# A change to a kernel

A Trainium2 kernel in raw Bass. Each change is traced through the code before it is run; then its result is given, and at the end why.

## The inputs

From the reference program:

~~~python
D_MODEL = 1024
BATCH = 1
SEQ = 512
DEPTH = 1
EPS = 1e-6
ROPE_THETA = 500000.0
ROT_FRAC = 4
GLA_HEADS = 4
GLA_DK = 64
GLA_DV = 128
GLA_GATE_RANK = 16
GLA_TAU = 16.0
GLA_CHUNK = 64
DSA_HEADS = 8
DSA_HD = 64
IDX_HEADS = 8
IDX_DIM = 64
DSA_TOPK_MAX = 256
Q_BLOCK = 128
N_GROUPS = 4
EXPERTS_PER_GROUP = 8
N_EXPERTS = N_GROUPS * EXPERTS_PER_GROUP
EXPERT_TOPK = 2
D_EXPERT = D_MODEL // 4
N_BRANCHES = 2
N_MOD = 6
GLA_QK = GLA_HEADS * GLA_DK
GLA_V = GLA_HEADS * GLA_DV
DSA_W = DSA_HEADS * DSA_HD
IDX_Q = IDX_HEADS * IDX_DIM
SPLIT_SIZES = (GLA_QK, GLA_QK, GLA_V, GLA_V, GLA_GATE_RANK,
               DSA_W, DSA_W, DSA_W, IDX_Q, IDX_DIM, IDX_HEADS,
               N_BRANCHES * D_MODEL)
D_IN = sum(SPLIT_SIZES)
kernel_name = "hybrid_gla_dsa_hmoe_block"
_drawn_inputs = setup_inputs
def setup_inputs(seed: int = 0) -> dict:
    key = jax.random.key(seed)
    ks = jax.random.split(key, 32)
    D = D_MODEL
    def nrm(k, shape, scale):
        return jax.random.normal(k, shape, jnp.float32) * scale
    def gain(k, n):
        return 1.0 + 0.02 * jax.random.normal(k, (DEPTH, n), jnp.float32)
    return {
        "x": nrm(ks[0], (BATCH, SEQ, D), 1.0),
        "c": nrm(ks[1], (BATCH, D), 1.0),
        "positions": jnp.broadcast_to(jnp.arange(SEQ, dtype=jnp.int32), (BATCH, SEQ)),
        "w_ada": nrm(ks[2], (DEPTH, D, N_MOD * D), 0.2 * D ** -0.5),
        "b_ada": nrm(ks[3], (DEPTH, N_MOD * D), 0.02),
        "g_pre_mix": gain(ks[4], D),
        "g_post_mix": gain(ks[5], D),
        "g_pre_ffn": gain(ks[6], D),
        "g_post_ffn": gain(ks[7], D),
        "w_in": nrm(ks[8], (DEPTH, D, D_IN), D ** -0.5),
        "w_gla_a2": nrm(ks[9], (DEPTH, GLA_GATE_RANK, GLA_QK), GLA_GATE_RANK ** -0.5),
        "b_gla_a": nrm(ks[10], (DEPTH, GLA_QK), 0.1),
        "g_gla_out": gain(ks[11], GLA_DV),
        "g_idx_k": gain(ks[12], IDX_DIM),
        "w_proj_gla": nrm(ks[13], (DEPTH, GLA_V, D), GLA_V ** -0.5),
        "w_proj_dsa": nrm(ks[14], (DEPTH, DSA_W, D), DSA_W ** -0.5),
        "w_out": nrm(ks[15], (DEPTH, D, D), D ** -0.5),
        "w_router_g": nrm(ks[16], (DEPTH, D, N_GROUPS), D ** -0.5),
        "b_router_g": nrm(ks[17], (DEPTH, N_GROUPS), 0.01),
        "w_router_e": nrm(ks[18], (DEPTH, D, N_EXPERTS), D ** -0.5),
        "b_router_e": nrm(ks[19], (DEPTH, N_EXPERTS), 0.01),
        "w_e_gate": nrm(ks[20], (DEPTH, N_EXPERTS, D, D_EXPERT), D ** -0.5),
        "w_e_up": nrm(ks[21], (DEPTH, N_EXPERTS, D, D_EXPERT), D ** -0.5),
        "w_e_down": nrm(ks[22], (DEPTH, N_EXPERTS, D_EXPERT, D), D_EXPERT ** -0.5),
    }
def setup_inputs(seed=0):
    import zlib
    import numpy as np
    out = dict(_drawn_inputs(seed))
    spreads = {}
    factors = {'g_pre_mix': 4.93,
     'g_post_mix': 8.0,
     'g_pre_ffn': 2.994,
     'g_post_ffn': 8.0,
     'b_gla_a': 5.221,
     'g_gla_out': 7.908,
     'g_idx_k': 6.909,
     'b_router_g': 5.991,
     'b_router_e': 5.545}
    for name, (base, spread) in spreads.items():
        noise = np.random.default_rng([zlib.crc32(name.encode()), seed]).standard_normal(out[name].shape)
        drawn = base * np.exp(spread * noise) if base else spread * noise
        out[name] = __import__('jax').numpy.asarray(drawn.astype(out[name].dtype))
    for name, factor in factors.items():
        out[name] = (out[name] * factor).astype(out[name].dtype)
    return out
~~~

## The kernel

This version passes the check below. Parts that the changes do not touch are left out, as marked.

~~~python
from contextlib import ExitStack
import numpy as np
import concourse.bass as bass
from concourse import mybir
ALU = mybir.AluOpType
ACT = mybir.ActivationFunctionType
F32 = mybir.dt.float32
F32R = mybir.dt.float32r
BF16 = mybir.dt.bfloat16
I32 = mybir.dt.int32
U32 = mybir.dt.uint32
AX = mybir.AxisListType
P = 128
D = 1024
SEQ = 512
TT = SEQ // P
KD = D // P
EPS = 1e-6
GLA_H, GLA_DK, GLA_DV, RANK = 4, 64, 128, 16
TAU = 16.0
HEADS, HD = 8, 64
TOPK = min(256, SEQ // 4)
ROT = HD // 4
# ... lines 24 to 28 left out
PAIRS = HEADS // 2
# ... lines 30 to 37 left out
TAKEN = -3e38
# ... lines 39 to 41 left out
NOV = 16
NOVP = NOV // 2
NPALL = NPAIR + NOVP
# ... lines 45 to 52 stand in the diff
GLA_AT = 8
WELEM = 3 * D * DE // P
class Bank:
    def __init__(self, full, free):
        self.full, self.free, self.at = full, free, {}
# ... lines 58 to 61 left out
def layer(nc, x, c, positions, w_ada, b_ada, g_pre_mix, g_post_mix, g_pre_ffn, g_post_ffn, w_in,
          w_gla_a2, b_gla_a, g_gla_out, g_idx_k, w_proj_gla, w_proj_dsa, w_out, w_router_g,
          b_router_g, w_router_e, b_router_e, w_e_gate, w_e_up, w_e_down, out):
# ... lines 65 to 77 left out
    with ExitStack() as ctx:
        place = {}
        def sb(name, shape, dt=F32):
            place[name] = (nc.sbuf_base + 31) // 32 * 32
            return ctx.enter_context(nc.sbuf_tensor(name, shape, dt))
        def rounded(name, n):
            return nc.alloc_sbuf_tensor_at(name + "_r", [P, n], F32R, offset=place[name])
        def sem(name):
            return ctx.enter_context(nc.semaphore(name))
# ... lines 87 to 92 left out
        qT = sb("qT", [P, PAIRS, SEQ])
        kv = sb("kv", [P, 4096])
        hT = kv[:, :].rearrange("p (k n) -> p k n", k=KD)
        kT = kv[:, 0:2048].rearrange("p (c n) -> p c n", c=PAIRS)
# ... lines 97 to 100 left out
        gqk = sb("gqk", [P, 4, SEQ])
        relu = gqk[:, :, :].rearrange("p (b h) n -> p b h n", b=2)
        gvs = sb("gvs", [P, 4096])
        gv = gvs[:, 0:2048].rearrange("p (t n) -> p t n", t=TT)
        gs = gvs[:, 2048:4096].rearrange("p (t n) -> p t n", t=TT)
        mk_mem = sb("mk_mem", [P, TT * SEQ])
        mask = mk_mem[:, 0:(TT - 1) * SEQ].rearrange("p (t n) -> p t n", n=SEQ)
# ... lines 108 to 123 left out
        prob = stage_mem.rearrange("p (b h n) -> p b h n", b=2, h=2)
        probT = sig_mem[:, 2048:4096].rearrange("p (b h n) -> p b h n", b=2, h=2)
        gla_mem = sb("gla_mem", [P, 3072])
        bT = gla_mem[:, 0:1024].rearrange("p (r n) -> p r n", r=2)
        scT = gla_mem[:, 1024:1536].rearrange("p (h n) -> p h n", h=4)
        kN = gla_mem[:, 1536:1792]
        state = gla_mem[:, 1792:2048].rearrange("p (r n) -> p r n", r=2)
        oan = gla_mem[:, 2048:2560]
        gmb = gla_mem[:, 1024:2048]
        gfb = gla_mem[:, 2048:3072]
# ... lines 134 to 137 left out
        ident = sb("ident", [P, P])
        ones = sb("ones", [P, P])
        ones_b = sb("ones_b", [P, P], BF16)
# ... lines 141 to 151 stand in the diff
        c32 = sb("c32", [P, KD, 32])
        scale1 = sb("scale1", [P, KD])
        scale2 = sb("scale2", [P, KD])
# ... lines 155 to 162 left out
        st = sb("st", [P, 64])
        wi = sb("wi", [P, TT, 8])
        m8 = sb("m8", [P, 8])
        sm = sb("sm", [P, 2, 8])
# ... lines 167 to 170 left out
        mask_f = mask[:, :, :].rearrange("p a n -> p (a n)")
# ... lines 172 to 193 left out
        arena_r, gvs_r, gqk_r, qT_r, kv_r, qs_r, mk_r, sig_r, gla_r = (rounded(name, n) for name, n in (
            ("arena", 4 * WELEM), ("gvs", 4096), ("gqk", 2048), ("qT", 2048), ("kv", 4096), ("qs_mem", 4096), ("mk_mem", TT * SEQ), ("sig_mem", 4096), ("gla_mem", 3072)))
# ... lines 196 to 211 left out
        in_units = [("in", O_GG), ("in", O_GV), ("in", O_BG), ("in", O_BG + D)]
        hi_units, lo_units = ((0,), (1, 2), (3,), ()), ((), (0,), (1,), (2, 3))
# ... lines 214 to 238 left out
        shift_b = gla_mem[:, 2048:3072].rearrange("p (k n) -> p k n", k=KD)
# ... lines 240 to 251 left out
        names = ["A0", "A1", "S0", "S1", "T0", "T1", "O", "G"]
        ps, bank = {}, {}
# ... lines 254 to 257 left out
        ld_vec, ld_rows, ld_pos = (sem(n) for n in ("ld_vec", "ld_rows", "ld_pos"))
# ... lines 259 to 262 left out
        vT_ready, rowb_ready, c_ready = sem("vT_ready"), sem("rowb_ready"), sem("c_ready")
# ... lines 264 to 269 left out
        qiT_ready, kiT_ready, qT_ready, kT_ready, val_ready = (sem(n) for n in ("qiT_ready", "kiT_ready", "qT_ready", "kT_ready", "val_ready"))
        gaT_ready, z_in, zexp_ready, b_ready = (sem(n) for n in ("gaT_ready", "z_in", "zexp_ready", "b_ready"))
# ... lines 272 to 278 stand in the diff
        sig_ready, mix_ready = sem("sig_ready"), sem("mix_ready")
        mixT_ready = [sem("mixT_act"), sem("mixT_dve")]
# ... lines 281 to 309 left out
        sum_banks = ((("T0", NPAIR), ("T1", NPAIR)), (("S1", None), ("G", NPAIR // 2)), (("O", NPAIR), ("S0", NPAIR // 2)), (("A0", NPAIR), ("A1", NPAIR)))
# ... lines 311 to 324 left out
        def filled(eng, turn, name=None):
            name = name or where[turn]
            eng.wait_ge(bank[name].full, bank[name].at[turn] + 1)
            return ps[name], bank[name].free
        @block.tensor
        def _(pe):
# ... lines 331 to 336 left out
            def take_next(kind, turn):
                name = f"{kind}{flip[kind] % 2}"
                flip[kind] += 1
# ... lines 340 to 352 stand in the diff
                    if k == 0:
                        pe.wait_ge(xn_ready, tt + 1)
                    last = nc.tensor.transpose(t[:, tt * P:(tt + 1) * P], x_in[:, tt, k * P:(k + 1) * P], ident[:, :])
# ... lines 356 to 372 left out
            def ada_sum(grp):
# ... lines 374 to 376 left out
                for j in range(4):
                    last = nc.tensor.matmul(o[32 * j:32 * j + 32, :], ones[:, 0:32], ada_acc[grp - 1][:, j * 512:(j + 1) * 512], start=True, stop=True)
                last.then_inc(bank["O"].full, 1)
            def ada_turn(grp):
                pe.wait_ge(mrow_ready, grp + 1)
                t, full = take_next("T", ("mod", grp))
                for q in range(4):
                    last = nc.tensor.transpose(t[:, q * P:(q + 1) * P], mrow[:, q * P:(q + 1) * P], ident[:, :])
# ... lines 385 to 466 left out
            def index_scores(tq, hp):
# ... lines 468 to 471 left out
                for hh in range(2):
                    s = take(f"S{hh}", ("idx", tq, hp))
                    nc.tensor.matmul(s[:, 0:n], qiT[64 * hh:64 * hh + 64, hp, tq * P:(tq + 1) * P], kiT[64 * hh:64 * hh + 64, 0:n],
                                     start=True, stop=True).then_inc(bank[f"S{hh}"].full, 1)
# ... lines 476 to 479 left out
            for n in WITH_PRODUCT:
# ... lines 481 to 484 left out
                if n in (0, 2):
# ... lines 486 to 489 left out
                    nc.tensor.matmul(z[:, :], a2[:, r * P:(r + 1) * P], gaT[:, :], start=True, stop=True).then_inc(bank["G"].full, 1)
                if n == 0:
                    ada_sum(2)
            def attn_scores(u):
                tq, hp = u // PAIRS, u % PAIRS
# ... lines 495 to 498 left out
                for hh in range(2):
                    s = take(f"S{hh}", ("att", u))
                    nc.tensor.matmul(s[:, 0:n], qT[64 * hh:64 * hh + 64, hp, tq * P:(tq + 1) * P], kT[64 * hh:64 * hh + 64, hp, 0:n],
                                     start=True, stop=True).then_inc(bank[f"S{hh}"].full, 1)
            def attn_turn(u):
                tq = u // PAIRS
# ... lines 505 to 510 left out
            def attn_out(u):
                tq, hp = u // PAIRS, u % PAIRS
# ... lines 513 to 537 left out
            def gla_out(ch):
                pe.wait_ge(sc_ready, 2 * ch + 2)
                pe.wait_ge(gv_ready, ch + 1)
# ... lines 541 to 574 left out
            for u in range(NU + 1):
                ch, odd = (u - GLA_AT) // 2, (u - GLA_AT) % 2
# ... lines 577 to 590 left out
            def gate_rows(dg, tag, names):
                for n, name in enumerate(names):
                    g = take(name, (tag, n))
                    nc.tensor.matmul(g[:, :], ones[:, :], dg[:, n * 512:(n + 1) * 512], start=True, stop=True).then_inc(bank[name].full, 1)
# ... lines 595 to 627 left out
            def router_bias():
# ... lines 629 to 633 left out
                last.then_inc(bank["G"].full, 1)
            def router(tt):
# ... lines 636 to 640 left out
                last.then_inc(bank["G"].full, 1)
# ... lines 642 to 725 left out
            nc.tensor.matmul(g[:, :], ones[:, :], diag_e[:, 512:1024], start=True, stop=True).then_inc(bank["A1"].full, 1)
# ... lines 727 to 803 left out
            with pe.If(n_ov > 0):
                with pe.Fori(0, n_ov) as v:
                    turn_rows(NPAIR + v, 0, NPAIR // 2 - 1 + v)
                    gate_up_product(NPAIR + v, 0, 1, OV_LOADS + v, "G", NPAIR // 2 + v)
# ... lines 808 to 820 left out
            def other_part(tt):
                pe.wait_ge(fss_ready, tt + 1)
                for half, (name, _) in enumerate(sum_banks[tt]):
                    last = nc.tensor.matmul(ps[name][:, :], ident[:, :], yc[:, tt, 0, 512 * half:512 * (half + 1)], start=False, stop=True)
# ... lines 825 to 833 left out
        def _(sp):
# ... lines 835 to 837 left out
            for n, v in enumerate(vecs):
                sp.dma_start(vrows[8 * n:8 * n + 8, :], v[0].rearrange("(k p) -> k p", p=P)).then_inc(ld_vec, 16)
# ... lines 840 to 845 stand in the diff
                    sp.wait_ge(ring_out, {4: 1, 5: 2, 6: 3, 18: 15}.get(n, n - 1))
                dst, s = slot_of(it), ring_in[n % 4]
# ... lines 848 to 938 left out
            with sp.If(n_ov > 0):
                with sp.Fori(0, n_ov) as v:
                    e_a = sp.value_load(ovi[0:1, bass.ds(2 * v, 1)], min_val=0, max_val=NE - 1)
                    e_b = sp.value_load(ovi[0:1, bass.ds(2 * v + 1, 1)], min_val=0, max_val=NE - 1)
                    next_gate_up(1, e_a, e_b, "G", NPAIR // 2 + v)
# ... lines 944 to 957 left out
        def _(pool):
            def step(ins):
                pstep_n[0] += 1
                ins.then_inc(pstep, 1)
# ... lines 962 to 971 stand in the diff
            pool.memset(ones[:, :], 1.0).then_inc(const_ready, 1)
            pool.wait_ge(const_ready, 2)
# ... lines 974 to 976 left out
            step(pool.affine_select(out=upto[:, :], in_=ones[:, :], compare_op=ALU.is_ge, fill=0.0, base=0,
                                    pattern=[[1, P]], channel_multiplier=-1))
            step(pool.memset(causal0[:, :], 0.0))
            step(pool.affine_select(out=causal0[:, :], in_=causal0[:, :], compare_op=ALU.is_ge, fill=HIDE, base=0,
# ... lines 981 to 995 left out
            def rope_stage(n):
# ... lines 997 to 1001 left out
                cs_, sn_, ns_ = (v.unsqueeze(1).broadcast_to([P, HEADS, HALF]) for v in (rope[:, 2, tt, :], rope[:, 3, tt, :], nsin[:, tt, :]))
# ... lines 1003 to 1011 left out
            def gla_exponents(ch):
                if ch:
                    filled(pool, ("o", ch - 1), "G")
                    filled(pool, ("o", ch - 1), "O")
                for r in range(2):
# ... lines 1017 to 1019 left out
                    pool.tensor_tensor(expo[:, r, 0:512].rearrange("p (i s) -> p i s", i=NB), ref.broadcast_to([P, NB, P]),
                                       b.unsqueeze(1).broadcast_to([P, NB, P]), ALU.subtract).then_inc(ex_sub, 1)
                    pool.tensor_tensor(expo[:, r, 512:640].rearrange("p (i t) -> p i t", i=NB), b3, ref.broadcast_to([P, NB, BLK]),
# ... lines 1023 to 1034 stand in the diff
                               shift_n.unsqueeze(2).broadcast_to([P, KD, P]), ALU.mult).then_inc(spread_rows, 1)
            filled(pool, ("out", 1, 0))
            filled(pool, ("out", 1, 1))
            pool.memset(xg[:, :, :], 0.0).then_inc(xg_clear, 1)
            pool.wait_ge(xg_clear, 1)
            pool.tensor_tensor(diag_e.rearrange("p (k n) -> p k n", k=KD), ident[:, :].unsqueeze(1).broadcast_to([P, KD, P]),
                               gatev[:, 1, :].unsqueeze(2).broadcast_to([P, KD, P]), ALU.mult).then_inc(spread_rows, 1)
# ... lines 1042 to 1082 left out
        def _(act):
            scratch = kv[:, 0:D]
            for tt in range(TT):
                act.wait_ge(ld_x[tt], 16)
                nc.scalar.activation(scratch[:, 0:D], x_in[:, tt, :], ACT.Square, accum_out=st[:, tt:tt + 1]).then_inc(ss_ready, 1)
                act.wait_ge(ss_ready, tt + 1)
            act.wait_ge(rs_ready, 1)
            nc.scalar.activation(st[:, 8:12], st[:, 4:8], ACT.Sqrt).then_inc(ss_ready, 1)
            act.wait_ge(vT_ready, 1)
            nc.scalar.activation(cs[:, :], vT[:, 34:42], ACT.Sigmoid).then_inc(c_ready, 1)
            act.wait_ge(sin_in, HALF + 1)
            nc.scalar.activation(rope[:, 3, :, :], rope[:, 0, :, :], ACT.Sin).then_inc(sin_out, 1)
            nc.scalar.activation(rope[:, 2, :, :], rope[:, 0, :, :], ACT.Sin, scale=0.5).then_inc(sin_out, 1)
# ... lines 1096 to 1147 left out
            nc.scalar.activation(st[:, 56:60], st[:, 52:56], ACT.Sqrt).then_inc(lnq_ready, 1)
# ... lines 1149 to 1175 left out
            def rectified(n):
                tq, hp = 1 + n // PAIRS, n % PAIRS
                w = (tq + 1) * P
                for hh in range(2):
# ... lines 1180 to 1182 left out
                    nc.scalar.activation(relu[:, n % 2, hh, 0:w], s[:, 0:w], ACT.Relu, scale=64 ** -0.5).then_inc(relu_ready, 1)
                    act.wait_ge(relu_ready, 2 * n + hh + 1)
                    act.sem_inc(free, 1)
            for n in WITH_PRODUCT:
# ... lines 1187 to 1191 left out
                if n == 5:
                    act.wait_ge(z_in, 1)
                    nc.scalar.activation(zz[:, 1, :, :], zz[:, 1, :, :], ACT.Exp).then_inc(zexp_ready, 1)
                    act.wait_ge(zexp_ready, 1)
                    nc.scalar.activation(zz[:, 2, :, :], zz[:, 1, :, :], ACT.Ln, bias=1.0).then_inc(zexp_ready, 1)
# ... lines 1197 to 1201 left out
            def simple(turn, dst, done, count, **kw):
                a, free = filled(act, turn)
                nc.scalar.activation(dst, a[:, :], kw.get("func", ACT.Copy), scale=kw.get("scale", 1.0)).then_inc(done, 1)
                act.wait_ge(done, count)
                act.sem_inc(free, 1)
            fill = [lambda cb=cb: simple((("in", O_GQ), cb), gqk[:, cb, :], gqk_ready, cb + 1, scale=GLA_DK ** -0.5 if cb < 2 else 1.0) for cb in range(4)]
            fill += [lambda tt=tt: simple((("in", O_GG), tt), gs[:, tt, :], gs_in, tt + 1, func=ACT.Silu) for tt in range(TT)]
            fill += [lambda tt=tt: simple((("in", O_GV), tt), gv[:, tt, :], gv_ready, tt + 1) for tt in range(TT)]
# ... lines 1210 to 1215 left out
            def gla_exp(ch):
                act.wait_ge(ex_in, ch + 1)
                nc.scalar.activation(expo[:, :, 0:640], expo[:, :, 0:640], ACT.Exp, scale=1.0 / TAU).then_inc(ex_exp, 1)
                b = bT[:, :, ch * P:(ch + 1) * P]
                nc.scalar.activation(expo[:, :, 640:768], b, ACT.Exp, scale=1.0 / TAU).then_inc(ex_exp, 1)
                for r in range(2):
                    nc.scalar.activation(expo[:, r, 768:896], b[:, r, :], ACT.Exp, bias=bend[:, r:r + 1], scale=-1.0 / TAU).then_inc(ex_exp, 1)
            gscr = gla_mem[:, 2560:2560 + P]
            def gla_squares(ch):
                for h in range(GLA_H):
                    o, _ = filled(act, ("o", ch), "GO"[h % 2])
# ... lines 1227 to 1232 stand in the diff
                tq, hp = u // PAIRS, u % PAIRS
                n = (tq + 1) * P
                ch, odd = (u - GLA_AT) // 2, (u - GLA_AT) % 2
                if not odd and 0 <= ch < TT:
# ... lines 1237 to 1248 stand in the diff
                    m = (vq + 1) * P
                    t, free = filled(act, ("p", v, 0))
                    if v == 0:
                        act.wait_ge(b_ready, 2 * TT)
                    if v >= 2:
                        filled(act, ("att", v - 2), "O")
# ... lines 1255 to 1260 stand in the diff
                    if q:
                        split_hi(in_units[u // 4], q)
                if fill:
                    fill.pop(0)()
                if u:
                    o, free = filled(act, ("att", v), "O")
# ... lines 1267 to 1269 left out
                if not odd and 0 <= ch < TT:
# ... lines 1271 to 1276 left out
                if u < NU and u % 4 == 0:
                    ring_wait(act, in_units[u // 4])
                    split_hi(in_units[u // 4], 0)
            scratch = gla_mem[:, 0:D]
            act.wait_ge(oa_ready, TT)
            split_hi("g")
            filled(act, ("gm", 0), "G")
# ... lines 1284 to 1309 left out
            def out_squares(tt, n):
                a, _ = filled(act, ("out", tt, n))
                nc.scalar.activation(scratch[:, 0:512], a[:, :], ACT.Square, accum_out=st[:, 29:30] if n else st[:, 56 + tt:57 + tt]).then_inc(rss_ready, 1)
                act.wait_ge(rss_ready, out_order.index((tt, n)) + 1)
            def out_root(tt):
                act.wait_ge(rms_ready, tt + 1)
                nc.scalar.activation(st[:, 31:32], st[:, 30:31], ACT.Sqrt).then_inc(rsq_ready, 1)
            def squares(tt):
# ... lines 1318 to 1320 left out
                nc.scalar.activation(scratch[:, 0:D], x1(tt), ACT.Square, accum_out=st[:, 33:34]).then_inc(xss_ready, 1)
# ... lines 1322 to 1330 left out
            def x1_root(tt):
                act.wait_ge(xms_ready, tt + 1)
                nc.scalar.activation(st[:, 35:36], st[:, 34:35], ACT.Sqrt).then_inc(xsq_ready, 1)
            def store_rows(tt):
# ... lines 1335 to 1337 left out
                nc.scalar.activation(xn2[:, tt % 2, :].rearrange("p (k q) -> p q k", k=KD), x1(tt).rearrange("p (q k) -> p q k", k=KD), ACT.Copy,
                                     scale=st[:, 60 + tt:61 + tt]).then_inc(xn2_ready, 1)
                act.wait_ge(xn2_ready, tt + 1)
                act.dma_start(xn_dram[tt * P:(tt + 1) * P, :], xn2[:, tt % 2, :]).then_inc(xn2_stored[tt % 2], 16)
            def shifted(dst, src, k, done, scale, shift):
                return nc.scalar.activation(dst, src, ACT.Identity, bias=shift[:, k:k + 1], scale=scale[:, k:k + 1]).then_inc(done, 1)
# ... lines 1344 to 1403 left out
            nc.scalar.activation(rt[:, 4, :], rt[:, 3, :], ACT.Exp).then_inc(ge_out, 1)
# ... lines 1405 to 1423 left out
            with act.If(n_ov > 0):
                with act.Fori(0, n_ov) as v:
                    rows_taken(NPAIR + v, 0)
                    gate_silu(NPAIR + v, 0, "G", NPAIR // 2 + v)
# ... lines 1428 to 1430 left out
            def first_choice(tt):
                act.wait_ge(yc_in[tt], 16)
                nc.scalar.activation(yc[:, tt, 0, :], yc[:, tt, 0, :], ACT.Copy, scale=rt[:, 9, tt:tt + 1]).then_inc(fw_ready, 1)
            def square(tt):
                if tt == 0:
                    act.wait_ge(sum_ready, 1)
                    nc.scalar.activation(scratch2, yc[:, tt, 0, :], ACT.Square, accum_out=st[:, tt:tt + 1]).then_inc(fms_ready, 1)
                    return
                act.wait_ge(sum_full, tt + 1)
                for half, (name, _) in enumerate(sum_banks[tt]):
                    n = tt + 20 * half
                    nc.scalar.activation(scratch2[:, 512 * half:512 * (half + 1)], ps[name][:, :], ACT.Square, accum_out=st[:, n:n + 1]).then_inc(fms_ready, 1)
            def rooted(tt):
                act.wait_ge(fsq_in, tt + 1)
                nc.scalar.activation(st[:, 8 + tt:9 + tt], st[:, 4 + tt:5 + tt], ACT.Sqrt).then_inc(fsq_ready, 1)
            nc.scalar.activation(st[:, 44:45], st[:, 34:35], ACT.Sqrt)
# ... lines 1447 to 1456 left out
        def _(dve):
# ... lines 1458 to 1461 left out
                dve.wait_ge(dstep, dn[0])
            V = nc.vector
# ... lines 1464 to 1470 stand in the diff
            step(V.tensor_copy(posf[:, :], posi[:, :]))
            for j in range(HALF):
# ... lines 1473 to 1491 left out
            V.tensor_tensor(c32[:, :, :], vT[:, 34:42].unsqueeze(2).broadcast_to([P, KD, 32]), cs[:, :].unsqueeze(2).broadcast_to([P, KD, 32]), ALU.mult).then_inc(c32_ready, 1)
            dve.wait_ge(sin_out, 2)
            step(V.tensor_tensor(rope[:, 1, :, :], rope[:, 2, :, :], rope[:, 2, :, :], ALU.mult))
            step(V.tensor_scalar(rope[:, 2, :, :], rope[:, 1, :, :], -2.0, 1.0, ALU.mult, ALU.add))
# ... lines 1496 to 1502 stand in the diff
                t, free = filled(dve, ("x", k))
                step(V.tensor_copy(hT[:, k, :], t[:, :]))
                dve.sem_inc(free, 1)
            def mod_take(grp):
                t, free = filled(dve, ("mod", grp))
                step(V.tensor_tensor(modT[:, grp, :].rearrange("p (j q) -> p j q", q=4), t[:, :].rearrange("p (q j r) -> p j q r", q=4, j=4)[:, :, :, 0],
                                     vT[:, 42 + 16 * grp:58 + 16 * grp].rearrange("p (j q) -> p j q", q=4), ALU.add))
                dve.sem_inc(free, 1)
            mod_take(0)
            step(V.scalar_tensor_tensor(scale1[:, :], modT[:, 0, 8:16], 1.0, vT[:, 0:8], ALU.add, ALU.mult))
# ... lines 1513 to 1516 left out
            def split_lo(key, q=None):
                src, lo, hi = splits[key]
                part = slice(None) if q is None else slice(1024 * q, 1024 * (q + 1))
                dve.wait_ge(hi_ready, split_at[key] + (4 if q is None else q + 1))
                V.tensor_tensor(lo[:, part], src[:, part], hi[:, part], ALU.subtract).then_inc(lo_ready, 4 if q is None else 1)
            split_lo("h")
            split_lo(("in", O_DK))
# ... lines 1524 to 1538 left out
            mu = st[:, 44:48].unsqueeze(2).broadcast_to([P, TT, 64])
# ... lines 1540 to 1547 left out
            step(V.tensor_tensor(ik, ik, st[:, 60:64].unsqueeze(2).broadcast_to([P, TT, 64]), ALU.mult))
            step(V.tensor_tensor(kin[:, :, 0, :], ik, g_ki_b.unsqueeze(1).broadcast_to([P, TT, 64]), ALU.mult))
# ... lines 1550 to 1557 left out
            split_lo(("in", O_DQ))
# ... lines 1559 to 1563 left out
            def topk_round(tq, w):
                work = mask[:, tq - 1, 0:w]
                step(V.max(m8[:, :], work))
                step(V.match_replace(work, m8[:, :], work, TAKEN))
            def topk_end(tq, w):
                work = mask[:, tq - 1, 0:w]
                step(V.tensor_scalar(work, work, TAKEN * 0.7, HIDE, ALU.is_gt, ALU.mult))
            def some(n):
# ... lines 1572 to 1582 stand in the diff
                    if h == 0:
                        ins = V.tensor_scalar(acc, relu[:, n % 2, hh, 0:w], wi[:, tq, 0:1], None, ALU.mult)
                    else:
                        ins = V.scalar_tensor_tensor(acc, relu[:, n % 2, hh, 0:w], wi[:, tq, h:h + 1], acc, ALU.mult, ALU.add)
                    ins.then_inc(relu_used, 1)
                    dve.wait_ge(relu_used, 2 * n + hh + 1)
                if hp == PAIRS - 1:
                    step(V.tensor_tensor(mask[:, tq - 1, tq * P:w], mask[:, tq - 1, tq * P:w], causal0[:, :], ALU.add))
                some(INDEX_ROUNDS[n])
                if hp == PAIRS - 1:
                    queue += [lambda tq=tq, w=w: topk_round(tq, w)] * (TOPK // 8 - 1)
                    queue.append(lambda tq=tq, w=w: (topk_round(tq, w), topk_end(tq, w)))
                if n in (2, 4):
                    r = n // 4
                    z, free = filled(dve, ("z", r), "G")
                    step(V.tensor_scalar(zz[:, 0, r, :], z[:, :], vT[:, 32 + r:33 + r], None, ALU.add))
# ... lines 1599 to 1601 left out
                if n == 8:
                    dve.wait_ge(zexp_ready, 2)
                    for r in range(2):
                        step(V.scalar_tensor_tensor(zz[:, 3, r, :], zz[:, 0, r, :], 0.0, zz[:, 2, r, :], ALU.min, ALU.subtract))
                        for ch in range(TT):
                            cut = slice(ch * P, (ch + 1) * P)
                            V.tensor_tensor_scan(bT[:, r, cut], ones[:, :], zz[:, 3, r, cut], 0.0, ALU.mult, ALU.add).then_inc(b_ready, 1)
                if n == 5:
                    mod_take(2)
                for key, q in lo_index.get(n, ()):
                    split_lo(key, q)
            def second_modulation():
# ... lines 1614 to 1617 left out
                step(V.tensor_tensor(gatev[:, 0, :], modT[:, 1, 0:8], vT[:, 16:24], ALU.mult))
                step(V.tensor_tensor(gatev[:, 1, :], modT[:, 2, 8:16], vT[:, 24:32], ALU.mult))
                step(V.scalar_tensor_tensor(scale_n, modT[:, 2, 0:8], 1.0, vT[:, 8:16], ALU.add, ALU.mult))
# ... lines 1621 to 1625 left out
            def gla_factors(ch):
                dve.wait_ge(gqk_ready, 4)
                dve.wait_ge(ex_exp, 4 * ch + 4)
                step(V.tensor_copy(dec[:, :], expo[:, :, 767]))
                for r in range(2):
                    q, k = gqk[:, r, ch * P:(ch + 1) * P], gqk[:, 2 + r, ch * P:(ch + 1) * P]
                    for lo, n, f in ((0, NB, k), (512, 2, q), (768, 1, k)):
                        e = expo[:, r, lo:lo + n * P].rearrange("p (i s) -> p i s", i=n)
                        V.tensor_tensor(e, e, f.unsqueeze(1).broadcast_to([P, n, P]), ALU.mult).then_inc(ex_ready, 1)
            def gla_mask(ch):
                for hh in range(2):
                    sc, free = filled(dve, ("sc", ch), "GO"[hh])
                    V.tensor_tensor(scT.rearrange("p (r a) n -> p r a n", a=2)[:, :, hh, :], sc[:, 0:256].rearrange("p (r n) -> p r n", r=2),
                                    upto[:, :].unsqueeze(1).broadcast_to([P, 2, P]), ALU.mult).then_inc(sc_ready, 1)
                    dve.wait_ge(sc_ready, 2 * ch + hh + 1)
                    dve.sem_inc(free, 1)
            def gla_state(ch):
                if ch == TT - 1:
                    return
                t, free = filled(dve, ("state", ch))
                for r in range(2):
                    if ch == 0:
                        V.tensor_copy(state[:, r, :], t[:, r * P:(r + 1) * P]).then_inc(state_ready, 1)
                    else:
# ... lines 1650 to 1661 stand in the diff
                    name, r = "GO"[h % 2], h // 2
                    V.scalar_tensor_tensor(oan[:, h * P:(h + 1) * P], ps[name][:, r * P:(r + 1) * P], st[:, 36 + h:37 + h],
                                           gs[:, ch, h * P:(h + 1) * P], ALU.mult, ALU.mult).then_inc(oan_ready, 1)
                dve.wait_ge(oan_ready, 4 * ch + 4)
                for name in ("G", "O"):
# ... lines 1667 to 1673 stand in the diff
                tq, hp = u // PAIRS, u % PAIRS
# ... lines 1675 to 1692 stand in the diff
                    t, free = filled(dve, ("p", v, 1))
                    if v >= 2:
                        filled(dve, ("att", v - 2), "O")
                    V.tensor_copy(probT[:, v % 2, 1, 0:m], t[:, 0:m]).then_inc(pT_ready[1], 1)
                    dve.wait_ge(pT_ready[1], v + 1)
                    dve.sem_inc(free, 1)
# ... lines 1699 to 1723 stand in the diff
            def gate_take(tag, dst):
                for n, name in enumerate(("G", "O")):
                    g, free = filled(dve, (tag, n), name)
                    step(V.tensor_copy(dst[:, n * 512:(n + 1) * 512], g[:, :]))
                    dve.sem_inc(free, 1)
            filled(dve, ("p", NU - 1, 0))
            diagonal()
            def mixing(n, tt):
# ... lines 1732 to 1736 left out
                if n == 0 and tt == 0:
                    filled(dve, ("att", TT * PAIRS - 1), "O")
# ... lines 1739 to 1743 left out
            split_lo("g")
            gate_take("gm", gmb)
            split_lo("q")
            split_lo(("proj", 0))
# ... lines 1748 to 1750 left out
            for n in range(2):
                for tt in range(TT):
# ... lines 1753 to 1756 left out
                    for key, q in after.get((n, tt), ()):
                        split_lo(key, q)
                if n == 0:
                    split_lo(("proj", 1))
                    split_lo(("out", 1), 0)
            for k in range(4, KD):
                mix_lo(k)
            def shifted(dst, src, k, done, scale, shift):
                return V.tensor_scalar(dst, src, scale[:, k:k + 1], shift[:, k:k + 1], ALU.mult, ALU.add).then_inc(done, 1)
# ... lines 1766 to 1799 left out
            def route(tt):
                g, free = filled(dve, ("lg", tt), "G")
                V.scalar_tensor_tensor(gp[:, tt, 0:GROUPS], g[:, 0:GROUPS], st[:, 60 + tt:61 + tt], b_rt_b[:, 0:GROUPS], ALU.mult, ALU.add).then_inc(dstep, 1)
# ... lines 1803 to 1816 left out
                odd = e12[:, :, tt, :].rearrange("p w (n a) -> p w n a", a=2)
# ... lines 1818 to 1821 left out
            def position(tt):
# ... lines 1823 to 1826 left out
                V.tensor_tensor(lo_hot[tt], spos[:, :, tt].unsqueeze(2).broadcast_to([P, 2, P]),
                                iota_lo[:, :].unsqueeze(1).broadcast_to([P, 2, P]), ALU.is_equal).then_inc(pos_ready, 1)
# ... lines 1829 to 1876 left out
            def more_positions():
# ... lines 1878 to 1902 left out
                V.tensor_tensor(lo_hot2[:, :, :], lo_n.unsqueeze(2).broadcast_to([P, nn, P]), iota_lo2.unsqueeze(1).broadcast_to([P, nn, P]), ALU.is_equal).then_inc(pos_ready, 1)
# ... lines 1904 to 2046 left out
~~~

## The check

Each version is built for the chip and then run in the instruction-level simulator with its race detector on. The run must end, and the outputs must be finite and agree with the reference within bounds. A version can fail by a data race, a semaphore race, a deadlock, NaN or inf, wrong values, a read of memory that it has not written, or a refusal by the build. The simulator fills memory that was never written with NaN and refuses most reads of bytes that still belong to an earlier tile.

## Change 1, to the kernel above

~~~diff
--- before.py
+++ after.py
@@ -45,8 +45,8 @@
 NONE = 2048.0
 NU = TT * PAIRS
 MOE_G = ("G", "S0")
-INDEX_ROUNDS = (0, 0, 0, 0, 4, 3, 4, 3, 4, 2, 2, 0)
-UNIT_ROUNDS = (3, 2, 3, 2, 3, 2, 2, 2, 2, 2, 2, 1, 0, 0, 0, 0)
+INDEX_ROUNDS = (0, 0, 0, 0, 4, 3, 4, 3, 4, 2, 0, 0)
+UNIT_ROUNDS = (5, 2, 3, 2, 3, 2, 2, 1, 2, 2, 2, 2, 0, 0, 0, 0)
 OV_LOADS = len(range(1, NPAIR, 3))
 WITH_PRODUCT = (0, 2, 4, 5, 6, 8, 9, 10)
 INSIDE = (1, 3, 7, 11)
@@ -141,11 +141,12 @@
         upto_b = sb("upto_b", [P, P], BF16)
         upto = sb("upto", [P, P])
         causal0 = sb("causal0", [P, P])
-        vrows = gla_mem[0:90, 1536:1664]
-        vT = sb("vT", [P, 90])
-        rows = gla_mem[0:1, 1664:1892]
-        rowb = sb("rowb", [P, 228])
-        g_out_b, g_ki_b, b_rt_b = rowb[:, 0:128], rowb[:, 128:192], rowb[:, 192:228]
+        vrows = gla_mem[0:91, 1536:1664]
+        vT = sb("vT", [P, 91])
+        g_out = vT[:, 90:91]
+        rows = gla_mem[0:1, 1664:1764]
+        rowb = sb("rowb", [P, 100])
+        g_ki_b, b_rt_b = rowb[:, 0:64], rowb[:, 64:100]
         mrow = gla_mem[:, 1024:1536]
         modT = sb("modT", [P, 3, 16])
         cs = sb("cs", [P, KD])
@@ -272,7 +273,7 @@
         relu_ready, relu_used = sem("relu_ready"), sem("relu_used")
         s_masked, p_exp, p_ready = (sem(n) for n in ("s_masked", "p_exp", "p_ready"))
         pT_ready, ob_ready = [sem("pT_ready0"), sem("pT_ready1")], sem("ob_ready")
-        gqk_ready, gv_ready, gs_in, gs_ready = (sem(n) for n in ("gqk_ready", "gv_ready", "gs_in", "gs_ready"))
+        gqk_ready, gv_ready, gs_in = (sem(n) for n in ("gqk_ready", "gv_ready", "gs_in"))
         ex_in, ex_exp, ex_ready = (sem(n) for n in ("ex_in", "ex_exp", "ex_ready"))
         kN_ready, sc_ready, state_ready, oss_ready, oms_ready, osq_ready, oan_ready, oa_ready = (
             sem(n) for n in ("kN_ready", "sc_ready", "state_ready", "oss_ready", "oms_ready", "osq_ready", "oan_ready", "oa_ready"))
@@ -340,13 +341,13 @@
                 where[turn] = name
                 return take(name, turn), bank[name].full
             pe.wait_ge(const_ready, 1)
-            pe.wait_ge(ld_vec, 16 * 7)
+            pe.wait_ge(ld_vec, 16 * 8)
             t, full = take_next("T", "vec")
-            nc.tensor.transpose(t[:, 0:90], vrows[:, :], ident[0:90, 0:90]).then_inc(full, 1)
+            nc.tensor.transpose(t[:, 0:91], vrows[:, :], ident[0:91, 0:91]).then_inc(full, 1)
             pe.wait_ge(const_ready, 2)
-            pe.wait_ge(ld_rows, 16 * 4)
+            pe.wait_ge(ld_rows, 16 * 3)
             g = take("G", "rows")
-            nc.tensor.matmul(g[:, 0:228], ones[0:1, :], rows[:, :], start=True, stop=True).then_inc(bank["G"].full, 1)
+            nc.tensor.matmul(g[:, 0:100], ones[0:1, :], rows[:, :], start=True, stop=True).then_inc(bank["G"].full, 1)
             for k in range(KD):
                 t, full = take_next("T", ("x", k))
                 for tt in range(TT):
@@ -840,6 +841,7 @@
             sp.dma_start(vrows[32:34, :], b_gla_a[0].rearrange("(k p) -> k p", p=P)).then_inc(ld_vec, 16)
             sp.dma_start(vrows[34:42, :], c[0].rearrange("(k p) -> k p", p=P)).then_inc(ld_vec, 16)
             sp.dma_start(vrows[42:90, :], b_ada[0].rearrange("(k p) -> k p", p=P)).then_inc(ld_vec, 16)
+            sp.dma_start(vrows[90:91, :], g_gla_out).then_inc(ld_vec, 16)
             def load(n):
                 it = items[n]
                 if n >= 4:
@@ -962,10 +964,9 @@
                 pool.wait_ge(pstep, pstep_n[0])
             pstep_n = [0]
             pool.dma_start(posi[:, :], positions[0].rearrange("(t p) -> p t", p=P), allow_slow_non_contiguous=True).then_inc(ld_pos, 16)
-            pool.dma_start(rows[:, 0:128], g_gla_out).then_inc(ld_rows, 16)
-            pool.dma_start(rows[:, 128:192], g_idx_k).then_inc(ld_rows, 16)
-            pool.dma_start(rows[:, 192:196], b_router_g).then_inc(ld_rows, 16)
-            pool.dma_start(rows[:, 196:228], b_router_e).then_inc(ld_rows, 16)
+            pool.dma_start(rows[:, 0:64], g_idx_k).then_inc(ld_rows, 16)
+            pool.dma_start(rows[:, 64:68], b_router_g).then_inc(ld_rows, 16)
+            pool.dma_start(rows[:, 68:100], b_router_e).then_inc(ld_rows, 16)
             step(pool.memset(ident[:, :], 0.0))
             pool.affine_select(out=ident[:, :], in_=ident[:, :], compare_op=ALU.not_equal, fill=1.0, base=0,
                                pattern=[[-1, P]], channel_multiplier=1).then_inc(const_ready, 1)
@@ -1023,12 +1024,8 @@
                                        ALU.subtract).then_inc(ex_sub, 1)
             pool.wait_ge(b_ready, 2 * TT)
             filled(pool, ("idx", TT - 1, PAIRS - 1), "S1")
-            pool.wait_ge(rowb_ready, 1)
             for tt in range(TT):
                 gla_exponents(tt)
-                pool.wait_ge(gs_in, tt + 1)
-                g3 = gs[:, tt, :].rearrange("p (h n) -> p h n", h=GLA_H)
-                pool.tensor_tensor(g3, g3, g_out_b.unsqueeze(1).broadcast_to([P, GLA_H, P]), ALU.mult).then_inc(gs_ready, 1)
             pool.wait_ge(oa_ready, TT)
             pool.wait_ge(h2m_ready, 1)
             pool.tensor_tensor(shift_b, ones[:, :].unsqueeze(1).broadcast_to([P, KD, P]),
@@ -1227,6 +1224,7 @@
                     r = h // 2
                     nc.scalar.activation(gscr, o[:, r * P:(r + 1) * P], ACT.Square, accum_out=st[:, 16 + h:17 + h]).then_inc(oss_ready, 1)
                     act.wait_ge(oss_ready, 4 * ch + h + 1)
+                nc.scalar.activation(st[:, 57:58], st[:, 28:29], ACT.Sqrt)
                 act.wait_ge(oms_ready, ch + 1)
                 nc.scalar.activation(st[:, 24:28], st[:, 20:24], ACT.Sqrt).then_inc(osq_ready, 1)
             for u in range(NU + 1):
@@ -1237,12 +1235,6 @@
                     if ch == 0:
                         act.wait_ge(b_ready, 2 * TT)
                     gla_exp(ch)
-                if u < NU:
-                    for hh in range(2):
-                        act.wait_ge(s_masked, 2 * u + hh + 1)
-                        z = 4 * (u % 2)
-                        nc.scalar.activation(prob[:, u % 2, hh, 0:n], prob[:, u % 2, hh, 0:n], ACT.Exp, bias=sm[:, hh, z:z + 1],
-                                             scale=-1.0, accum_out=sm[:, hh, z + 2:z + 3]).then_inc(p_exp, 1)
                 if u:
                     v = u - 1
                     vq, vp = v // PAIRS, v % PAIRS
@@ -1255,6 +1247,12 @@
                     nc.scalar.copy(probT[:, v % 2, 0, 0:m], t[:, 0:m]).then_inc(pT_ready[0], 1)
                     act.wait_ge(pT_ready[0], v + 1)
                     act.sem_inc(free, 1)
+                if u < NU:
+                    for hh in range(2):
+                        act.wait_ge(s_masked, 2 * u + hh + 1)
+                        z = 4 * (u % 2)
+                        nc.scalar.activation(prob[:, u % 2, hh, 0:n], prob[:, u % 2, hh, 0:n], ACT.Exp, bias=sm[:, hh, z:z + 1],
+                                             scale=-1.0, accum_out=sm[:, hh, z + 2:z + 3]).then_inc(p_exp, 1)
                 if odd and 0 <= ch < TT:
                     gla_squares(ch)
                 for q in hi_units[u % 4] if u < NU else ():
@@ -1464,7 +1462,7 @@
             def rsqrt_in(dst, src, n):
                 return V.tensor_scalar(dst, src, 1.0 / n, EPS, ALU.mult, ALU.add)
             t, free = filled(dve, "vec")
-            V.tensor_copy(vT[:, :], t[:, 0:90]).then_inc(vT_ready, 1)
+            V.tensor_copy(vT[:, :], t[:, 0:91]).then_inc(vT_ready, 1)
             dve.wait_ge(vT_ready, 1)
             dve.sem_inc(free, 1)
             dve.wait_ge(ld_pos, 16)
@@ -1496,7 +1494,7 @@
             step(V.tensor_scalar(nsin[:, :, :], rope[:, 3, :, :], -1.0, None, ALU.mult))
             dve.sem_inc(rope_ready, 1)
             g, free = filled(dve, "rows", "G")
-            V.tensor_copy(rowb[:, :], g[:, 0:228]).then_inc(rowb_ready, 1)
+            V.tensor_copy(rowb[:, :], g[:, 0:100]).then_inc(rowb_ready, 1)
             dve.wait_ge(rowb_ready, 1)
             dve.sem_inc(free, 1)
             for k in range(1, KD, 2):
@@ -1572,11 +1570,26 @@
                 for _ in range(n):
                     if queue:
                         queue.pop(0)()
+            def masked(u):
+                tq = u // PAIRS
+                w, z = (tq + 1) * P, 4 * (u % 2)
+                for hh in range(2):
+                    s, free = filled(dve, ("att", u), f"S{hh}")
+                    if u >= 2:
+                        filled(dve, ("p", u - 2, hh))
+                    hidden = causal0[:, :] if tq == 0 else mask[:, tq - 1, 0:w]
+                    V.tensor_tensor_reduce(out=prob[:, u % 2, hh, 0:w], in0=s[:, 0:w], in1=hidden, scale=-HD ** -0.5, scalar=3e38,
+                                           op0=ALU.add, op1=ALU.min, accum_out=sm[:, hh, z:z + 1]).then_inc(s_masked, 1)
+                    dve.wait_ge(s_masked, 2 * u + hh + 1)
+                    dve.sem_inc(free, 1)
             dve.wait_ge(const_ready, 4)
             for n in range(3 * PAIRS):
                 tq, hp = 1 + n // PAIRS, n % PAIRS
                 w = (tq + 1) * P
                 acc = mask[:, tq - 1, 0:w]
+                if n == 3 * PAIRS - 1:
+                    filled(dve, ("dq", TT - 1))
+                    masked(0)
                 for hh in range(2):
                     h = 2 * hp + hh
                     dve.wait_ge(relu_ready, 2 * n + hh + 1)
@@ -1650,12 +1663,13 @@
                         V.scalar_tensor_tensor(state[:, r, :], state[:, r, :], dec[:, r:r + 1], t[:, r * P:(r + 1) * P], ALU.mult, ALU.add).then_inc(state_ready, 1)
                 dve.wait_ge(state_ready, 2 * ch + 2)
                 dve.sem_inc(free, 1)
-            def gla_norm(ch):
+            def gla_mean(ch):
                 dve.wait_ge(oss_ready, 4 * ch + 4)
                 rsqrt_in(st[:, 20:24], st[:, 16:20], GLA_DV).then_inc(oms_ready, 1)
+            def gla_norm(ch):
                 dve.wait_ge(osq_ready, ch + 1)
                 step(V.reciprocal(st[:, 36:40], st[:, 24:28]))
-                dve.wait_ge(gs_ready, ch + 1)
+                dve.wait_ge(gs_in, ch + 1)
                 if ch:
                     filled(dve, ("oa", ch - 1))
                 for h in range(GLA_H):
@@ -1667,7 +1681,7 @@
                     dve.sem_inc(bank[name].free, 1)
             def gla_take(ch):
                 t, free = filled(dve, ("oa", ch))
-                V.tensor_copy(gqk[:, :, ch * P:(ch + 1) * P], t[:, :].rearrange("p (c n) -> p c n", c=4)).then_inc(oa_ready, 1)
+                V.tensor_scalar(gqk[:, :, ch * P:(ch + 1) * P], t[:, :].rearrange("p (c n) -> p c n", c=4), g_out, None, ALU.mult).then_inc(oa_ready, 1)
                 dve.wait_ge(oa_ready, ch + 1)
                 dve.sem_inc(free, 1)
             for u in range(NU + 1):
@@ -1675,18 +1689,8 @@
                 w = (tq + 1) * P
                 z = 4 * (u % 2)
                 ch, odd = (u - GLA_AT) // 2, (u - GLA_AT) % 2
-                if u == 0:
-                    filled(dve, ("dq", TT - 1))
-                if u < TT * PAIRS:
-                    for hh in range(2):
-                        s, free = filled(dve, ("att", u), f"S{hh}")
-                        if u >= 2:
-                            filled(dve, ("p", u - 2, hh))
-                        hidden = causal0[:, :] if tq == 0 else mask[:, tq - 1, 0:w]
-                        V.tensor_tensor_reduce(out=prob[:, u % 2, hh, 0:w], in0=s[:, 0:w], in1=hidden, scale=-HD ** -0.5, scalar=3e38,
-                                               op0=ALU.add, op1=ALU.min, accum_out=sm[:, hh, z:z + 1]).then_inc(s_masked, 1)
-                        dve.wait_ge(s_masked, 2 * u + hh + 1)
-                        dve.sem_inc(free, 1)
+                if 0 < u < NU:
+                    masked(u)
                 if u:
                     v = u - 1
                     m = (v // PAIRS + 1) * P
@@ -1699,25 +1703,32 @@
                 if not odd and 0 <= ch < TT:
                     gla_factors(ch)
                 if u < TT * PAIRS:
-                    some(UNIT_ROUNDS[u] // 2)
+                    before = UNIT_ROUNDS[u] // 2 if u else 0
+                    some(before)
                     for hh in range(2):
                         dve.wait_ge(p_exp, 2 * u + hh + 1)
                         step(V.reciprocal(sm[:, hh, z + 3:z + 4], sm[:, hh, z + 2:z + 3]))
                         V.tensor_scalar(prob[:, u % 2, hh, 0:w], prob[:, u % 2, hh, 0:w], sm[:, hh, z + 3:z + 4], None, ALU.mult).then_inc(p_ready, 1)
-                    some((UNIT_ROUNDS[u] + 1) // 2)
+                if odd and 0 <= ch < TT:
+                    gla_state(ch)
+                    gla_mean(ch)
+                if u < NU:
+                    some(UNIT_ROUNDS[u] - before)
                 if u == 1:
                     second_modulation()
                 if odd and 0 <= ch < TT:
-                    gla_state(ch)
                     gla_norm(ch)
                 if odd and -1 <= ch < TT - 1:
                     gla_clamp(ch + 1)
-                for q in lo_units[u % 4] if u < NU else ():
+                late = not odd and 0 <= ch < TT
+                for q in lo_units[u % 4] if u < NU and not late else ():
                     split_lo(in_units[u // 4], q)
                 if not odd and 0 < ch <= TT:
                     gla_take(ch - 1)
-                if not odd and 0 <= ch < TT:
+                if late:
                     gla_mask(ch)
+                    for q in lo_units[u % 4]:
+                        split_lo(in_units[u // 4], q)
             def diagonal():
                 V.tensor_tensor(diag[:, :].rearrange("p (k n) -> p k n", k=KD), ident[:, :].unsqueeze(1).broadcast_to([P, KD, P]),
                                 gatev[:, 0, :].unsqueeze(2).broadcast_to([P, KD, P]), ALU.mult).then_inc(gd_ready, 1)
~~~

### Trace

1. Hunks in order:
 - `INDEX_ROUNDS`/`UNIT_ROUNDS`: how many top-k rounds run at each point.
 - `vrows`, `vT` go from 90 to 91; `rows`, `rowb` from 228 to 100; `g_out` becomes a column of `vT`.
 - `gs_ready` is dropped.
 - PE: `ld_vec` 16*8, `ld_rows` 16*3, a 91-wide transpose, a 100-wide matmul (T bank, G bank).
 - SP: one more DMA into `vrows[90:91]`. Pool: three row DMAs, no gs multiply, no `rowb_ready` wait.
 - ACT: a new Sqrt from `st[:, 28:29]` into `st[:, 57:58]`; the softmax Exp moves after the probT copy.
 - DVE: `masked(u)` is factored out, with `masked(0)` at n = 11; `gla_norm` is split; `gla_take` scales; state/mean, `some` and `split_lo` are reordered.

2. Top-k counts. TOPK = min(256, 128) = 128, so each of three query blocks queues 15 + 1 = 16 entries, 48 in all, added after n = 3, 7, 11. New index rounds: 4+3+4+3 for n = 4..7 is 14, then 4+2 makes 20. Block 1 (16) is finished at n = 8, and four rounds of block 2 run. New unit rounds: 5+2+3+2+3+2+2+1+2+2+2+2 = 28, and 20+28 = 48. `masked(4)` needs 16 done: has at least 20. `masked(8)` needs 32: 20+20 = 40. `masked(12)` needs 48: reached at u = 11. With `before` 0 at u = 0, all 5 run in the second call. No mask is read early.

3. Loads. Rows 0..31 are four vectors, then 32:34, 34:42, 42:90 make seven DMAs, and row 90 is the eighth: 128. `ld_rows` has three increments: 48. `vrows` is `gla_mem[0:91, 1536:1664]` and `rows` is `gla_mem[0:1, 1664:1764]`: disjoint. The transpose takes [91, 128] with a 91x91 identity to [128, 91], one PSUM bank. `mod_take(2)` reads `vT` 74:90, so column 90 is only the gain. `g_ki_b` 64 + `b_rt_b` 36 = 100 matches the matmul. Closed.

4. Gain moved after the transpose. Does it scale the right axis? `oan` holds head h at `h * P` with dv on the free axis; after the transpose dv is on partitions and `c` is the head. `g_out` is [P, 1] with g_gla_out[p] on partition p, so it broadcasts over heads and tokens correctly. The Vector engine may read a [P, 1] scalar. `vT` was copied by DVE and waited on with `dve.wait_ge(vT_ready, 1)`. The gain commutes with the other factors. Closed.

5. Removal of `gs_ready`. `gla_norm` now waits `gs_in, ch + 1`, which `simple(...)` increments from the Silu of `gs[:, tt, :]`. Fill entries 4..7 run at u = 4..7 and chunk 0 is normed at u = 9. Pool runs freer, but `gla_exponents(ch)` still waits for `("o", ch - 1)` on G and O; the removed multiply touched only `gs`. Pool used `rowb_ready` for `g_out_b` alone in the printed lines. Closed.

6. `masked(0)` at the head of n = 11: can it block what it waits for? It needs `("att", 0)` on S0/S1, which follows idx 11 there. ACT `rectified(11)` frees those banks; its relu slot is 11 % 2 = 1, last used by n = 9, and DVE has finished n = 9 and n = 10. So it needs nothing from DVE's n = 11. `filled(dve, ("dq", TT - 1))` still precedes the write into `prob`, and `const_ready, 4` covers `causal0`. PE lines 495 to 498 and `lo_index` are left out, so a further dependence cannot be excluded; nothing printed shows one.

7. ACT order. At u, ACT now first waits `("p", v, 0)` with v = u - 1, whose `p_ready` was issued by DVE in iteration u - 1. DVE at u issues `masked(u)`, then its own probT copy waiting `("p", v, 1)`, then waits `p_exp`. At u = 1: `p_ready` of unit 0 is out, the transposes run, ACT copies, then Exp of unit 1. Middle u = 9: the same, then `gla_squares(0)`. At u = 16 Exp is skipped. `prob[:, u % 2]` is reused only after `("p", u - 2, hh)`. No cycle seen.

8. DVE at odd u. `gla_state` and `gla_mean` come after both `p_ready` increments. `gla_mean` waits `oss_ready, 4*ch+4`; ACT reaches `gla_squares` after Exp of u, whose inputs were made in `masked(u)`. ACT waits `oms_ready`, then raises `osq_ready`, which `gla_norm` waits for. At ch = 0 the counts are 4, 1, 1; at ch = 3, 16, 4, 4. The state/norm order is unchanged. For u = 10 and 14, `split_lo` q = 1 runs after `gla_mask`; q = 1 was made by ACT at u % 4 == 1, and (2, 3) still follow at odd u. Closed on printed lines.

9. The new Sqrt, destination: `st[:, 57:58]` lies in 56:60, used by the earlier `st[:, 56:60]` Sqrt, long past, and later rewritten by `out_squares` at tt = 1. The Trainium skill says ScalarE's queue is strict FIFO. Chunk to chunk, `osq_ready` goes to DVE's `gla_norm`, which frees G and O before the next `("o", ch + 1)`. No live value is lost.

10. Its source: who writes `st[:, 28:29]` before u = 9? Printed writes by then are 0:4, 8:12, 56:60, and from this section 16:20 (accumulators 16+h), 20:24, 24:28, 36:40. Printed reads add 4:8, 44:48, 52:56, 60:64. `st[:, 24:28]` ends at column 27; the slice 28:29 is one past it. Nearby columns 29, 30, 31 belong to `out_squares` and `out_root`, which run after attention. No printed line writes column 28, and `st = sb("st", [P, 64])` does not fill it. The Sqrt also stands ahead of `act.wait_ge(oms_ready, ch + 1)`, so not even the mean orders it. The comparable warm-up `nc.scalar.activation(st[:, 44:45], st[:, 34:35], ACT.Sqrt)` takes a column that `x1_root` already reads. An unseen fill of `st`, or an earlier DVE write of column 28, would save it; those DVE lines are left out.

11. Weighing. Counts, gain axis, rounds and reorderings close. The one operand without a visible producer is `st[:, 28:29]`, first read at u = 9 on every schedule. Unless a left-out line fills it, that cell holds the simulator's NaN fill and the read is of never-written memory. The result in column 57 is discarded, so wrong outputs are not the expected form. The forecast is a refused read, with a pass possible if column 28 is initialised out of sight.

Verdict before the run: it reads memory that it has not written, or goes out of bounds (chance of passing: 45 in 100).

### Result

The version read memory that it had not written, or went out of bounds.

~~~text
RuntimeError: Attempt to read data for sbuf tensor st (id: 36) accessed memory that's uninitialized
~~~

## Trying a fix

Step 10 found it: the uninitialized bytes of `st` in the message are likely column 28, source of the new Sqrt. Column 16, whose writes `oss_ready` confirms, supplies a value. Counting the Sqrt on `osq_ready` also orders its repeated access; the DVE wait doubles accordingly.

~~~diff
--- before.py
+++ after.py
@@ -1225,5 +1225,5 @@
                     nc.scalar.activation(gscr, o[:, r * P:(r + 1) * P], ACT.Square, accum_out=st[:, 16 + h:17 + h]).then_inc(oss_ready, 1)
                     act.wait_ge(oss_ready, 4 * ch + h + 1)
-                nc.scalar.activation(st[:, 57:58], st[:, 28:29], ACT.Sqrt)
+                nc.scalar.activation(st[:, 57:58], st[:, 16:17], ACT.Sqrt).then_inc(osq_ready, 1)
                 act.wait_ge(oms_ready, ch + 1)
                 nc.scalar.activation(st[:, 24:28], st[:, 20:24], ACT.Sqrt).then_inc(osq_ready, 1)
@@ -1668,5 +1668,5 @@
                 rsqrt_in(st[:, 20:24], st[:, 16:20], GLA_DV).then_inc(oms_ready, 1)
             def gla_norm(ch):
-                dve.wait_ge(osq_ready, ch + 1)
+                dve.wait_ge(osq_ready, 2 * ch + 2)
                 step(V.reciprocal(st[:, 36:40], st[:, 24:28]))
                 dve.wait_ge(gs_in, ch + 1)
~~~

Column 16 holds head 0's sum of squares, and ACT has waited for it. DVE only reads it meanwhile. Each chunk now raises `osq_ready` twice, so the waits are 2, 4, 6 and 8, and the next chunk's Sqrt follows the release of G and O. A left-out user of `osq_ready` would miscount, and the moved splits or `masked(0)` may hide a race or deadlock; the printed orders make a pass likelier. Chance of passing: 77 in 100.

The patched version passed the check.

The pass bears out the new source: column 16 is written and waited for, so the patch cures the read and keeps the early Sqrt. The increment on `osq_ready` and the doubled DVE wait add more order than the fault needed: the real root already follows in ACT's queue. That part was not tested alone. The feared left-out user of `osq_ready` did not show. The patched version was not run on a chip.

## Why change 1 failed

The deciding rule is in the check's own statement: a version can fail by a read of memory that it has not written; here the new Sqrt's read failed it even though the result is discarded. Before the change, the only Sqrt in `gla_squares` read `st[:, 20:24]` behind `act.wait_ge(oms_ready, ch + 1)`.

On a chip (not run) likely only the checker objects: the printed code never uses the result, and column 57 is rewritten by `out_squares` at tt = 1. The Trainium skill ("ScalarE: Activation LUTs") gives special inputs such as NaN a per-function result, not a fault.

The trace in hindsight. The forecast named the right fault. Step 10 decided it by listing the columns of `st` and finding 28 without a writer.

One detail in step 10 is false: "Printed writes by then are 0:4, 8:12, 56:60, and from this section 16:20 (accumulators 16+h), 20:24, 24:28, 36:40". On the first trip `st[:, 24:28]` is written just after the new Sqrt, and `st[:, 36:40]` later still, by `gla_norm` after `osq_ready`. The write of `st[:, 20:24]` by `gla_mean` is not ordered before the new Sqrt either, which stands ahead of the `oms_ready` wait. Column 28 is in none of them.

The result and the repair settle step 10's doubt about an unseen fill: column 28 had none before the read. Steps 6 and 10 rested partly on left-out lines. The patched version touches only the new Sqrt and the `osq_ready` wait, so the reorderings of steps 6 to 8, with step 8's count for `osq_ready` now doubled, and the counts of steps 2 and 3 ran clean there.

To carry over. When a change adds an instruction whose result is thrown away, look up the writer of its source columns as for any other operand, and check that its write is ordered before the read.
